# A change to a kernel

A Trainium2 kernel in raw Bass. Each change is traced through the code before it is run; then its result is given, and at the end why.

## The inputs

From the reference program:

~~~python
D_MODEL = 1024
BATCH = 1
SEQ = 512
DEPTH = 1
N_MOD = 6
EPS = 1e-6
GM_CHUNK = 128
GM_HEAD = 128
GM_GROUPS = D_MODEL // GM_HEAD
GM_WIDTH = GM_GROUPS * GM_HEAD
SSM_INNER = 2 * D_MODEL
SSM_HEAD_DIM = 64
SSM_HEADS = SSM_INNER // SSM_HEAD_DIM
SSM_GROUPS = 8
SSM_STATE = 128
SSM_CONV = 4
SSM_CHUNK = 128
CONV_DIM = SSM_INNER + 2 * SSM_GROUPS * SSM_STATE
D_FF = 4 * D_MODEL
IN_SIZES = (GM_WIDTH, GM_WIDTH, SSM_INNER, CONV_DIM, SSM_HEADS, D_MODEL, D_MODEL)
IN_WIDTH = sum(IN_SIZES)
CHUNK = 64
D_MIX = D_MODEL
D_POOL = D_MIX // 2
POOL_WINDOWS = (2, 4, 8, 16)
N_POOL_GROUPS = len(POOL_WINDOWS)
POOL_GROUP = D_POOL // N_POOL_GROUPS
D_RWKV = D_MIX - D_POOL
RWKV_HEAD = 64
N_RWKV_HEADS = D_RWKV // RWKV_HEAD
DECAY_LORA = 64
AAA_LORA = 64
D_SHIFT = 3 * D_RWKV + DECAY_LORA + AAA_LORA
D_IN = 2 * D_POOL + D_SHIFT + D_RWKV
NORM_EPS = 1e-6
GN_EPS = 64e-5
_drawn_inputs = setup_inputs
def setup_inputs(seed=0):
    out = dict(first_inputs(seed))
    for name, value in second_inputs(seed + 1).items():
        if name != "x":
            out[name + "_2"] = value
    return out
def setup_inputs(seed=0):
    import zlib
    import numpy as np
    out = dict(_drawn_inputs(seed))
    spreads = {}
    factors = {'b_mod': 2.683,
     'gm_norm_w': 8.0,
     'gm_bs': 3.859,
     'conv_b': 8.0,
     'd_skip': 5.315,
     'ssm_norm_w': 5.3,
     'pool_scale_2': 3.527,
     'a0_2': 3.133,
     'k_k_2': 6.323,
     'gn_gain_2': 3.035,
     'gn_bias_2': 7.32}
    for name, (base, spread) in spreads.items():
        noise = np.random.default_rng([zlib.crc32(name.encode()), seed]).standard_normal(out[name].shape)
        drawn = base * np.exp(spread * noise) if base else spread * noise
        out[name] = jnp.asarray(drawn.astype(out[name].dtype))
    for name, factor in factors.items():
        out[name] = (out[name] * factor).astype(out[name].dtype)
    return out
~~~

## The kernel

This version passes the check below. Parts that the changes do not touch are left out, as marked.

~~~python
from contextlib import ExitStack
import concourse.bass as bass
from concourse import mybir
F32 = mybir.dt.float32
F32R = mybir.dt.float32r
BF16 = mybir.dt.bfloat16
U8 = mybir.dt.uint8
ALU = mybir.AluOpType
ACTF = mybir.ActivationFunctionType
P = 128
EM05 = 0.6065306597126334
T = 512
NC = 4
D = 1024
KT = 8
NEG = -1.0e30
DONE = object()
BLOCKS = (1, 2)
OFF = dict(u=0, v=1024, z=2048, x=4096, b=6144, c=7168, dt=8192, ga=8224, gb=9248)
OFF2 = dict(ua=0, ga=512, r=1024, k=1536, v=2048, lr=2560, gb=2688)
WINDOWS = [[("k", 0), ("r", 0), ("v", 0), ("gb", 0), ("ua", 0)],
           [("k", 1), ("r", 1), ("v", 1), ("ga", 0), ("gb", 1), ("ua", 1)],
# ... lines 23 to 26 left out
def build_program(nc, A, out, blocks):
    ctx = ExitStack()
    def sb(name, shape, dt=F32, c=ctx):
        return c.enter_context(nc.sbuf_tensor(name, shape, dt))
    def sem(name):
        return ctx.enter_context(nc.semaphore(name))
    def region(kb, *tensors):
        with ExitStack() as c:
            if kb:
                sb(f"pad_{tensors[0][0]}", [P, kb * 256], F32, c)
            return [sb(*t, c=c) for t in tensors]
    XT = sb("XT", [P, KT, T])
    ident = sb("ident", [P, P])
# ... lines 40 to 48 left out
    small = sb("small", [P, 64])
# ... lines 50 to 52 left out
    wlo = [sb(f"wlo{i}", [P, KT, 128], F32R) for i in range(3)]
    Hh = sb("Hh", [P, KT, T], F32R)
    Hl = sb("Hl", [P, KT, T], F32R)
    tmp = [sb(f"tmp{i}", [P, T]) for i in range(3)]
    acc = sb("acc", [P, T])
    rb = sb("rb", [P, T])
    EPS, GEPS, warm = small[:, 0:1], small[:, 1:2], small[:, 60:61]
    YB, = region(0, ("YB", [P, 16, T]))
    V, = region(32, ("V", [P, NC, D]))
    mbuf = region(32, *((f"mbuf{i}", [P, KT, P]) for i in range(4)))
    cfb = region(48, *((f"cfb{j}", [P, T]) for j in range(6)))
    YA, = region(48, ("YA", [P, KT, T]))
# ... lines 65 to 74 left out
    CF = [stemps[0:6], cfb]
# ... lines 76 to 78 left out
    GA, = region(82, ("GA", [P, KT, T]))
    GB, = region(32, ("GB", [P, KT, T]))
# ... lines 81 to 85 left out
    wm = region(32, *((f"wm{i}", [P, KT, 256]) for i in range(4)))
    wm += region(73, *((f"wm{i}", [P, KT, 256]) for i in range(4, 8)))
    macc, = region(105, ("macc", [P, 256]))
    mrow, = region(68, ("mrow", [1, 1024]))
    names2 = [("KR0", [P, 2, T]), ("KR1", [P, 2, T]), ("bt0", [P, T]), ("bt1", [P, T]),
              ("kt0", [P, T]), ("kt1", [P, T]), ("VT", [P, T]), ("Vn", [P, T]), ("Bn", [P, T]), ("Kn", [P, T]),
              ("KA", [P, 4, 2, 2, 64]), ("QG", [P, 2, 4, 2, 64]), ("Pb", [P, 8, P]), ("Sb", [P, 8, P]),
              ("CS", [P, 9, 64]), ("Rp", [P, 8, 64])]
    names2 += [(n, [P, T]) for n in ("Ln", "Xx", "Tt", "AU", "RB", "RK", "Ww")]
    names2 += [(f"wk{i}", [P, T]) for i in range(5)]
    names2 += [("Y", [P, KT, T]), ("YT", [P, T]), ("GT", [P, T]), ("BO0", [P, T]), ("BO1", [P, T])]
    names2 += [(f"pad{i}", [P, T + 16]) for i in range(3)]
    names2 += [("LR", [P, T]), ("WU", [P, T]), ("PW", [P, T]), ("bd", [P, P]), ("fx0", [P, 32]), ("fx1", [P, 32]),
               ("rc", [P, 16]), ("omka", [P, 4]), ("mt", [P, P]), ("id64", [P, 64]), ("rs", [P, T])]
    names2 += [(f"msk{i}", [P, 64], U8) for i in range(9)]
    Z = {n[0]: t for n, t in zip(names2, region(0, *names2))}
    Y = Z["Y"]
    WSG, WA, WCS, WIP, WK = (Z[f"wk{i}"] for i in range(5))
    WKK, WR = acc, rb
    MX = [Z[f"msk{q}"] for q in range(6)]
    M_LO, M_SU, M_U = (Z[f"msk{q}"] for q in (6, 7, 8))
    OT, = region(0, ("OT", [P, 2, D]))
    PS = ctx.enter_context(nc.psum_tensor("PS", [P, 8, T], F32))
    BK = [PS[:, i, :] for i in range(8)]
    where, fill1, fill2 = {}, [], []
    vec = lambda name: A[name].rearrange("a (n p) -> (a n) p", p=P)
    vec1 = lambda name: A[name].rearrange("(n p) -> n p", p=P)
    def put(fill, tile, at, name, ap, n):
        fill.append((pr[tile][at:at + n, :], ap))
        where[name] = (tile, at)
        return at + n
# ... lines 117 to 131 left out
    def colr(name, m, n):
        tile, r0 = where[name]
        return (pcA, pcB, pcC)[tile][:, r0 + m:r0 + m + n]
    def col(name, m):
        return colr(name, m, 1)
    def cw(tap, tile):
        return pcA[:, tap * 32 + tile:tap * 32 + tile + 1]
    def cols(w, c0, n=128, k0=0, kt=KT):
        return w[k0 * 128:(k0 + kt) * 128, c0:c0 + n].rearrange("(k p) n -> p k n", p=P)
    W_IN, W_MOD, W2 = A["w_in"][0], A["w_mod"][0], A["w_in_2"][0]
    tiles, tile0 = [], {}
    def weight(name, *aps):
        tile0[name] = len(tiles)
        tiles.extend(aps)
# ... lines 146 to 164 left out
            weight(("f1", 16 * f + m), cols(A["w_ff1"][0], (16 * f + m) * 128))
        for m in range(8):
            weight(("f2", 8 * f + m), cols(A["w_ff2"][0], m * 128, k0=16 * f), cols(A["w_ff2"][0], m * 128, k0=16 * f + 8))
    weight(("lr", 0), cols(W2, OFF2["lr"]))
    for n, m in ORDER2:
        weight((n + "2", m), cols(W2, OFF2[n] + m * 128))
    for m in range(8):
        weight(("o7", m), cols(A["w_out_2"][0], m * 128, kt=7))
    weight(("o8", 0), A["w_out_2"][0][7 * 128:8 * 128, :].rearrange("p (m n) -> p m n", n=P))
    NT = len(tiles)
    def last_tile(name):
        return tile0[name] + (2 if name[0] == "f2" else 1)
    N_PAR2 = 16 * 11
    N_BC, N_WS, N_W2 = N_PAR2 + 64, N_PAR2 + 80, N_PAR2 + 128
    s_const, s_par, s_x, s_par2 = sem("s_const"), sem("s_par"), sem("s_x"), sem("s_par2")
# ... lines 180 to 182 left out
    s_whi, s_wlo, s_tile = sem("s_whi"), sem("s_wlo"), sem("s_tile")
# ... lines 184 to 199 left out
    s_xt, s_sq, s_acc, s_sums, s_sqrt, s_rstd = (sem(n) for n in ("s_xt", "s_sq", "s_acc", "s_sums", "s_sqrt", "s_rstd"))
    s_diag, s_spread, s_nb = sem("s_diag"), sem("s_spread"), sem("s_nb")
    s_relu, s_f2 = sem("s_relu"), sem("s_relu2")
    s_hi, s_lo = sem("s_split_hi"), sem("s_split_lo")
    B_YA, B_B2, B_B1, B_MX, B_H2, B_FF, B_H3, B_Y = 8, 16, 24, 32, 40, 48, 80, 88
    s_m2, s_xr, s_x2 = sem("s_masks"), sem("s_x_row"), sem("s_x2")
# ... lines 206 to 210 left out
    s_id, s_gr, s_gc, s_avc, s_avd = (sem(n) for n in ("s_id", "s_gram", "s_gcopy", "s_av_act", "s_av_dve"))
    s_lw, s_ww, s_lx, s_xx = (sem(n) for n in ("s_lw", "s_ww", "s_lx", "s_xx"))
    s_q, s_qa, s_qd, s_p, s_pv, s_pe = (sem(n) for n in ("s_q", "s_q_act", "s_q_dve", "s_p", "s_p_act", "s_p_dve"))
    s_s, s_sc, s_sb, s_y, s_yc = (sem(n) for n in ("s_s", "s_sc", "s_sb", "s_y", "s_yc"))
    s_gm, s_gmd, s_gs, s_gn = (sem(n) for n in ("s_gm", "s_gmd", "s_gs", "s_gn"))
    s_gt, s_pu, s_pg, s_pm, s_py = (sem(n) for n in ("s_gt", "s_pool_u", "s_pool_g", "s_pool_m", "s_pool_y"))
    s_xo, s_xg = sem("s_xo"), sem("s_xg")
    s_ott, s_ot, s_out = sem("s_out_turned"), sem("s_ot"), [sem("s_out0"), sem("s_out1")]
    ring, freed_by = {}, [(s_pc, 5)] * 3
    def turn(name, sm, value, bank=None):
        b = len(ring) % 3 if bank is None else bank
        ring[name] = (BK[b], *freed_by[b])
        freed_by[b] = (sm, value)
    turn(("dt", 0), s_dta, 1)
# ... lines 225 to 253 left out
    turn(("spread", 0), s_nb, 8)
    for f in range(2):
        for m in range(16):
            turn(("f1", 16 * f + m), s_relu, 16 * f + m + 1)
        for m in range(8):
            turn(("f2", 8 * f + m), s_xt, 8 + 8 * f + m + 1)
    turn(("sums", 1), s_sqrt, 2)
    turn(("sums", 2), s_rstd, 3)
    turn(("spread", 1), s_nb, 16)
    turn(("spread", 2), s_xr, 1)
    padn, shiftn, nt2 = {("lr", 0): 1}, {("lr", 0): 1}, 0
    for f in range(4):
        for n, m in ([("ua", f - 1)] if f else []) + [("k", f), ("r", f), ("v", f)] + ([("ua", 3)] if f == 3 else []):
            padn[(n + "2", m)] = len(padn) + 1
        for n in ("k", "r", "v"):
            shiftn[(n + "2", f)] = len(shiftn) + 1
    def turn2(name, sm, value):
        nonlocal nt2
        turn(name, sm, value, nt2 % 2)
        nt2 += 1
    turn2(("lr", 0), s_pad, 1)
    for f, window in enumerate(WINDOWS):
        turn(("dw", f), s_sgm, 2 * f + 1, 2)
        turn(("da", f), s_sgm, 2 * f + 2, 2)
        turn(("hk", f), s_ks, f + 1, 2)
        turn(("hv", f), s_bo, f + 1, 2)
        if f > 0:
            turn(("pm", f - 1), s_py, f, 2)
        for n, m in window:
            name = (n + "2", m)
            if n == "ga":
                turn2(name, s_pg, m + 1)
            elif n == "gb":
                turn2(name, s_gt, m + 1)
            else:
                turn2(name, s_pad, padn[name])
    turn(("pm", 3), s_py, 4, 2)
    for m in range(8):
        turn2(("o7", m), s_xo, m + 1)
    for m in range(8):
        turn(("o8", m), s_xo, 8 + m + 1, m % 3)
    turn(("sums", 3), s_sqrt, 4, 2)
    pads = {("lr", 0): (1, (s_m2, 16 + 3))}
    for f in range(4):
        pads[("k2", f)] = (0, (s_pu, f - 1) if f > 1 else (s_shift, shiftn[("v2", 0)]) if f else (s_m2, 16 + 3))
        pads[("r2", f)] = (1, (s_pu, f - 1) if f > 1 else (s_shift, shiftn[("r2", 0)]) if f else (s_shift, 1))
        pads[("v2", f)] = (0, (s_shift, shiftn[("k2", f)]))
        pads[("ua2", f)] = (2, (s_pu, f) if f else (s_m2, 16 + 3))
    def pad_of(name):
        return Z[f"pad{pads[name][0]}"]
    def pad_free(name):
        return pads[name][1]
# ... lines 306 to 310 left out
    DT, AA, CU, NCU, EC, WE, EL, SC = (dts[:, i, :] for i in range(8))
    def sp_program(sp):
        def load(t):
            if t >= 3:
                sp.wait_ge(s_wlo, t - 2)
            kt = tiles[t].shape[1]
            sp.dma_start(raw[t % 3][:, 0:kt, :], tiles[t]).then_inc(s_raw[t % 3], 16)
        def load_mod(q):
            if q < 4:
                sp.wait_ge(s_modc, 1)
            else:
                sp.wait_ge(s_mac, q - 3)
            sp.dma_start(mbuf[q % 4][:, :, :], cols(W_MOD, (16 + q) * 128)).then_inc(s_mraw[q % 4], 16)
        for to, ap in fill1:
            sp.dma_start(to, ap).then_inc(s_par, 16)
        for c in range(NC):
            sp.dma_start(xnat[:, c, :], A["x"][0, c * 128:(c + 1) * 128, :]).then_inc(s_x, 16)
        for i in range(8):
            sp.dma_start(wm[i][:, :, :], cols(W_MOD, i * 256, 256)).then_inc(s_wm[i], 16)
        for t in range(3):
            load(t)
        for to, ap in fill2:
            sp.dma_start(to, ap).then_inc(s_par2, 16)
        sp.wait_ge(s_pc, 5)
        for i, name in enumerate(("dt_bias", "a_log", "d_skip")):
            sp.dma_start(bc[:, i, :], A[name].to_broadcast([P, 32])).then_inc(s_par2, 16)
        sp.dma_start(bsb[:, :, :], A["gm_bs"].rearrange("a g i -> a (g i)").to_broadcast([P, D])
                     .rearrange("p (g i) -> p g i", g=KT)).then_inc(s_par2, 16)
        mod_after = {tile0[("cv", q)] + 2: q for q in range(32)}
        for t in range(3, NT):
            load(t)
            if t in mod_after:
                load_mod(mod_after[t])
            if t == tile0[("u", 0)] + 2:
                sp.wait_ge(s_yb, 16)
                sp.dma_start(wraw[:, :, :], A["gm_ws"][0].rearrange("g i j -> i g j")).then_inc(s_par2, 16)
            if t == tile0[("lr", 0)] + 2:
                sp.wait_ge(s_xt, 24)
                sp.dma_start(Z["WU"][0:64, :], A["w_up_2"][0]).then_inc(s_par2, 16)
                sp.dma_start(Z["WU"][64:128, :], A["a_up_2"][0]).then_inc(s_par2, 16)
                sp.dma_start(Z["PW"][:, :].rearrange("p (g d) -> p g d", g=4),
                             A["pool_w_2"][0].rearrange("g c d -> c g d")).then_inc(s_par2, 16)
        for c in range(NC):
            sp.wait_ge(s_ot, 2 * c + 2)
            sp.dma_start(out[0, c * 128:(c + 1) * 128, :], OT[:, c % 2, :]).then_inc(s_out[c % 2], 16)
        sp.wait_ge(s_out[0], 32)
        sp.wait_ge(s_out[1], 32)
    LEVELS = [1, 2, 4, 8, 16, 32]
    N_C0 = 16 + 3 + 4 + 2 + 4 + 9 + 2
    N_BD = N_C0 + 3
    N_MSK = N_BD + 6 * 6 + 3 * 3
    def pool_program(pool):
        pool.memset(ident[:, :], 0.0).then_inc(s_const, 1)
        pool.wait_ge(s_const, 1)
        pool.affine_select(out=ident[:, :], in_=ident[:, :], compare_op=ALU.not_equal, fill=1.0, base=0,
# ... lines 366 to 368 left out
        pool.affine_select(out=triu[:, :], in_=ones[:, :], compare_op=ALU.is_ge, fill=0.0, base=0,
                           pattern=[[1, P]], channel_multiplier=-1).then_inc(s_const, 1)
        pool.tensor_copy(identb[:, :], ident[:, :]).then_inc(s_const, 1)
        pool.memset(maskb[:, :], 0.0).then_inc(s_const, 1)
        pool.wait_ge(s_const, 6)
# ... lines 374 to 385 left out
                pool.tensor_tensor(w[:, 0:n, :], w[:, 0:n, :], w[:, n:2 * n, :], ALU.add).then_inc(s_pool, 1)
                own += 1
            pool.wait_ge(s_pool, own)
            if q >= 2:
                pool.wait_ge(s_mtot, q - 1)
            pool.tensor_tensor(mac[q % 2][:, :], w[:, 0, :], w[:, 1, :], ALU.add).then_inc(s_mac, 1)
        pool.wait_ge(s_tile, last_tile(("f2", 15)))
        pool.wait_ge(s_xt, 24)
        n2 = 0
        def m2(ins):
            nonlocal n2
            ins.then_inc(s_m2, 1)
            n2 += 1
        for i in range(16):
# ... lines 400 to 442 left out
        for m8, base, step, mult in ((M_LO, -1, -1, 1), (M_SU, -1, 1, -1), (M_U, 0, 1, -1)):
# ... lines 444 to 452 left out
    def pe_program(pe):
        side, main = [iter(())], [iter(())]
        def step():
            next(side[0], DONE)
            next(main[0], DONE)
        def drain():
            for _ in side[0]:
                pass
        def gemm(name, xh, xl, base=None, at=(), order=None):
            bank, fs, fv = ring[name]
            pe.wait_ge(fs, fv)
            first, end = tile0[name], last_tile(name)
            for t in range(first, end):
                s = t % 3
                kt = tiles[t].shape[1]
                pe.wait_ge(s_whi, t + 1)
                pe.wait_ge(s_wlo, t + 1)
                for k in (order or range(kt)):
                    kk = (t - first) * KT + k
                    at_k = order.index(k) if order else kk
                    if base is not None:
                        pe.wait_ge(s_hi, base + at_k + 1)
                        pe.wait_ge(s_lo, base + at_k + 1)
                    pe.matmul(bank[:, :], whi[s][:, k, :], xh[:, kk, :], start=kk == 0, stop=False)
                    pe.matmul(bank[:, :], whi[s][:, k, :], xl[:, kk, :], start=False, stop=False)
                    last = pe.matmul(bank[:, :], wlo[s][:, k, :], xh[:, kk, :], start=False,
                                     stop=t == end - 1 and k == (order or range(kt))[-1])
                    if k == (order or range(kt))[-1]:
                        last.then_inc(s_tile, 1)
                    if k in at:
                        step()
            return bank
# ... lines 485 to 497 left out
        bk = BK[7]
# ... lines 499 to 543 left out
        def ssd(g):
            F = CF[g % 2]
# ... lines 546 to 615 left out
        def mod_total(q):
            bank, fs, fv = ring[("mod", q)]
            pe.wait_ge(fs, fv)
            pe.wait_ge(s_mac, q + 1)
            pe.matmul(bank[:, 0:1], mac[q % 2][:, :], ones[:, 0:1], start=True, stop=True).then_inc(s_mtot, 1)
# ... lines 621 to 634 left out
        def v_turn(m):
            bank, fs, fv = ring[("vt", m)]
            pe.wait_ge(fs, fv)
            pe.wait_ge(s_vg, m + 1)
            for c in range(NC):
                tr = pe.transpose(bank[:, c * 128:(c + 1) * 128], tmp[m % 3][:, c * 128:(c + 1) * 128], ident[:, :])
            tr.then_inc(s_vt, 1)
# ... lines 642 to 654 left out
        def sgu(m):
            if m == 0:
                pe.wait_ge(s_vn, 1)
                pe.wait_ge(s_wsT, 2)
            if m >= 2:
                pe.wait_ge(s_sgq, m - 1)
            for c in range(NC):
                ms = pe.matmul(BK[3 + m % 2][:, c * 128:(c + 1) * 128], V[:, c, m * 128:(m + 1) * 128], wsT[:, m, :],
                               start=True, stop=True)
            ms.then_inc(s_sg, 1)
# ... lines 665 to 680 left out
        def sums(n, src, sq, ac):
            bank, fs, fv = ring[("sums", n)]
            pe.wait_ge(fs, fv)
            pe.wait_ge(s_sq, sq)
            pe.wait_ge(s_acc, ac)
            for c in range(NC):
                ms = pe.matmul(bank[:, c:c + 1], src[:, c * 128:(c + 1) * 128], ones[:, 0:1], start=True, stop=True)
            ms.then_inc(s_sums, 1)
        def spread(n, src):
            bank, fs, fv = ring[("spread", n)]
            pe.wait_ge(fs, fv)
            pe.wait_ge(s_diag, n + 1)
            pe.matmul(bank[:, :], ones[:, :], src[:, :], start=True, stop=True).then_inc(s_spread, 1)
# ... lines 694 to 702 left out
        bd = Z["bd"]
        spread(1, acc)
        spread(2, rb)
        def low_rank(f, q, name):
            bank, fs, fv = ring[(name, f)]
            pe.wait_ge(fs, fv)
            pe.matmul(bank[:, :], Z["WU"][q:q + 64, f * 128:(f + 1) * 128], Z["LR"][q:q + 64, :],
                      start=True, stop=True).then_inc(s_dw, 1)
        def head_sums(name, src):
            bank, fs, fv = ring[name]
            pe.wait_ge(fs, fv)
            pe.matmul(bank[:, :], bd[:, :], src[:, :], start=True, stop=True).then_inc(s_hs, 1)
        def pooled(m):
            bank, fs, fv = ring[("pm", m)]
            pe.wait_ge(fs, fv)
            pe.wait_ge(s_pu, m + 1)
            pe.matmul(bank[:, :], Z["PW"][:, m * 128:(m + 1) * 128], WKK[:, :], start=True, stop=True).then_inc(s_pm, 1)
        def prep(f):
            late = 4 if f == 0 else 0
            for s in range(8 * len(WINDOWS[f])):
# ... lines 723 to 730 left out
                    pe.wait_ge(s_kq, f + 1)
                    pe.wait_ge(s_m2, N_BD)
                    head_sums(("hk", f), tmp[1])
                if s == 31:
                    pe.wait_ge(s_rec, f + 1)
                    head_sums(("hv", f), WR)
                if s == 41 and f > 0:
                    pooled(f - 1)
                yield
        HALF = [slice(0, 64), slice(64, 128)]
        QUADS = [(par, h) for par in range(2) for h in range(2)]
        def rwkv(f):
            KR, bt, kt = Z[f"KR{f % 2}"], Z[f"bt{f % 2}"], Z[f"kt{f % 2}"]
            Vn, Bn, Kn, KA, QG = (Z[n] for n in ("Vn", "Bn", "Kn", "KA", "QG"))
# ... lines 745 to 749 left out
            def gram(left):
                for j in range(4):
                    for par, h in QUADS:
                        c = 2 * j + par
                        ms = pe.matmul(BK[3 + h][HALF[par], j * 128:(j + 1) * 128], left[HALF[h], c * 64:(c + 1) * 64],
                                       KR[HALF[h], :, c * 64:(c + 1) * 64], start=True, stop=True)
                ms.then_inc(s_gr, 1)
            def natural(src):
                for j in range(4):
                    ms = pe.transpose(BK[7][:, j * 128:(j + 1) * 128], src(j), ident[:, :])
                ms.then_inc(s_nt, 1)
# ... lines 761 to 881 left out
            pe.wait_ge(s_yc, f + 1)
            pe.matmul(BK[7][:, :], bd[:, :], YT[:, :], start=True, stop=True).then_inc(s_gm, 1)
            yield
            pe.wait_ge(s_gs, 2 * f + 1)
            pe.wait_ge(s_gmd, f + 1)
            pe.matmul(BK[7][:, :], bd[:, :], Ww[:, :], start=True, stop=True).then_inc(s_gm, 1)
            yield
            yield
        ALL = range(KT)
# ... lines 891 to 893 left out
            for n, m in WINDOWS[f]:
                gemm((n + "2", m), Hh, Hl, None, ALL)
            drain()
            side[0] = rwkv(f)
        step()
        pooled(3)
        for m in range(KT):
            gemm(("o7", m), Hh, Hl, B_Y, ALL, K7)
        drain()
        t = tile0[("o8", 0)]
        s = t % 3
        pe.wait_ge(s_whi, t + 1)
        pe.wait_ge(s_wlo, t + 1)
        pe.wait_ge(s_hi, B_Y + 8)
        pe.wait_ge(s_lo, B_Y + 8)
        for m in range(KT):
            bank, fs, fv = ring[("o8", m)]
            pe.wait_ge(fs, fv)
            pe.matmul(bank[:, :], whi[s][:, m, :], Hh[:, 7, :], start=True, stop=False)
            pe.matmul(bank[:, :], whi[s][:, m, :], Hl[:, 7, :], start=False, stop=False)
            pe.matmul(bank[:, :], wlo[s][:, m, :], Hh[:, 7, :], start=False, stop=True).then_inc(s_tile, 1)
        sums(3, acc, 32, 28)
        for c in range(NC):
            for q in range(2):
                i = 2 * c + q
                bk = BK[3 + i % 4]
                if c == 0:
                    pe.wait_ge(s_xg, 4 * q + 4)
                if i == 0:
                    pe.wait_ge(s_gn, 4)
                if i >= 4:
                    pe.wait_ge(s_ot, i - 3)
                for j in range(4):
                    m = q * 4 + j
                    tr = pe.transpose(bk[:, j * 128:(j + 1) * 128], XT[:, m, c * 128:(c + 1) * 128], ident[:, :])
                tr.then_inc(s_ott, 1)
    def act_program(act):
        side, main = [iter(())], [iter(())]
        def step(n=1):
            for _ in range(n):
                next(side[0], DONE)
                next(main[0], DONE)
        def drain():
            for _ in side[0]:
                pass
        def hi(t):
            if t >= NT:
                return
            s = t % 3
            kt = tiles[t].shape[1]
            act.wait_ge(s_raw[s], 16 * (t // 3 + 1))
            if t >= 3:
                act.wait_ge(s_tile, t - 2)
            act.activation(whi[s][:, 0:kt, :], raw[s][:, 0:kt, :], ACTF.Copy).then_inc(s_whi, 1)
        def slot(name):
            for t in range(tile0[name], last_tile(name)):
                hi(t + 2)
        def bank_of(name):
            act.wait_ge(s_tile, last_tile(name))
            return ring[name][0]
        act.wait_ge(s_x, 64)
        for c in range(NC):
            act.activation(xs[:, c, :], xnat[:, c, :], ACTF.Square, accum_out=small[:, 4 + c:5 + c]).then_inc(s_rx, 1)
        act.wait_ge(s_rx, 4)
        act.wait_ge(s_pc, 3)
        act.activation(small[:, 4:8], small[:, 4:8], ACTF.Sqrt, bias=EPS, scale=1.0 / D).then_inc(s_rx, 1)
        act.wait_ge(s_pc, 1)
        act.activation(cact[:, :], colr("c", 0, 8), ACTF.Silu).then_inc(s_cact, 1)
# ... lines 962 to 1016 left out
        def gate_z(i):
            g, j = divmod(i, 2)
            bank = bank_of(("z", i))
            if g >= 2:
                act.wait_ge(s_zt, 4 * g - 4)
            act.activation(CF[g % 2][4 + j][:, :], bank[:, :], ACTF.Tanh, scale=0.5).then_inc(s_ct, 1)
# ... lines 1023 to 1072 left out
        def v_copy(m):
            act.wait_ge(s_vt, m + 1)
            act.activation(V[:, :, m * 128:(m + 1) * 128], c3(ring[("vt", m)][0][:, :]), ACTF.Copy).then_inc(s_v, 1)
# ... lines 1076 to 1134 left out
        def square(m, xt, ac):
            act.wait_ge(s_xt, xt)
            if m == 0:
                act.activation(acc[:, :], XT[:, 0, :], ACTF.Square).then_inc(s_sq, 1)
            else:
                if m >= 4:
                    act.wait_ge(s_acc, ac + m - 3)
                act.activation(tmp[m % 3][:, :], XT[:, m, :], ACTF.Square).then_inc(s_sq, 1)
# ... lines 1143 to 1168 left out
                    act.wait_ge(s_tile, last_tile(("f2", 7)))
# ... lines 1170 to 1192 left out
                act.wait_ge(s_tile, last_tile(("f2", 15)))
# ... lines 1194 to 1196 left out
        def pad_in(name):
            bank = bank_of(name)
            act.wait_ge(*pad_free(name))
            act.activation(pad_of(name)[:, 16:], bank[:, :], ACTF.Copy).then_inc(s_pad, 1)
        def gate_a(m):
            bank = bank_of(("ga2", m))
            act.wait_ge(s_py, m)
            act.activation(tmp[2][:, :], bank[:, :], ACTF.Silu).then_inc(s_pg, 1)
        def gate_b(m):
            bank = bank_of(("gb2", m))
            act.wait_ge(s_gn, m)
            act.activation(Z["GT"][:, :], bank[:, :], ACTF.Silu).then_inc(s_gt, 1)
        L = EM05
        def low_rank(f, i):
            act.wait_ge(s_dw, 2 * f + i + 1)
            act.wait_ge(s_rec, f)
            act.wait_ge(s_pc, 6)
            act.activation((WSG, WA)[i][:, :], ring[(("dw", "da")[i], f)][0][:, :], ACTF.Sigmoid,
                           bias=col(("w0_2", "a0_2")[i], f)).then_inc(s_sgm, 1)
# ... lines 1216 to 1259 left out
        def natural(f, i, dst):
            act.wait_ge(s_nt, 4 * f + i + 1)
            if i == 0:
                act.wait_ge(s_y, f)
            act.activation(dst, BK[7][:, :], ACTF.Copy).then_inc(s_nat, 1)
        def rwkv(f):
# ... lines 1266 to 1321 left out
            act.wait_ge(s_y, f + 1)
            act.wait_ge(s_gn, f)
            act.activation(Z["YT"][:, :].rearrange("p (j a t) -> p a j t", j=4, a=2), pair(5), ACTF.Copy).then_inc(s_yc, 1)
            yield
            act.wait_ge(s_gmd, f + 1)
            act.activation(Z["Ww"][:, :], Z["YT"][:, :], ACTF.Square).then_inc(s_gs, 1)
            yield
            act.wait_ge(s_gm, 2 * f + 2)
            act.activation(Z["Ww"][:, :], BK[7][:, :], ACTF.Sqrt, bias=GEPS, scale=1.0 / 64).then_inc(s_gs, 1)
            yield
            yield
        def tile_steps(name, n):
            for k in range(n):
                step()
                if k == 2:
                    slot(name)
# ... lines 1338 to 1346 left out
        def y_hi(m):
            act.wait_ge(s_py, m + 1) if m < 4 else act.wait_ge(s_gn, m - 3)
            act.activation(Hh[:, m, :], Y[:, m, :], ACTF.Copy).then_inc(s_hi, 1)
        act.wait_ge(s_tile, last_tile(("ga2", 3)))
        for m in K7:
            y_hi(m)
        for m in range(KT):
            tile_steps(("o7", m), 7)
        drain()
        y_hi(7)
        for m in range(KT):
            act.wait_ge(s_xo, 8 + m + 1)
            if m == 0:
                act.activation(acc[:, :], XT[:, 0, :], ACTF.Square).then_inc(s_sq, 1)
            else:
                if m >= 4:
                    act.wait_ge(s_acc, 21 + m - 3)
                act.activation(tmp[m % 3][:, :], XT[:, m, :], ACTF.Square).then_inc(s_sq, 1)
            act.wait_ge(s_sq, 24 + m + 1)
            act.activation(XT[:, m, :], XT[:, m, :], ACTF.Copy, scale=col("final_gain_2", m)).then_inc(s_xg, 1)
        act.activation(warm, EPS, ACTF.Sqrt).then_inc(s_act, 1)
        act.wait_ge(s_sums, 4)
        act.activation(small[:, 24:28], ring[("sums", 3)][0][:, 0:4], ACTF.Sqrt, bias=EPS,
                       scale=1.0 / D).then_inc(s_sqrt, 1)
        for c in range(NC):
            for q in range(2):
                i = 2 * c + q
                act.wait_ge(s_ott, i + 1)
                if i == 0:
                    act.wait_ge(s_rstd, 5)
                    act.wait_ge(s_lo, B_Y + 8)
                if c >= 2 and q == 0:
                    act.wait_ge(s_out[c % 2], 16 * (c // 2))
                act.activation(OT[:, c % 2, q * 512:(q + 1) * 512], BK[3 + i % 4][:, :], ACTF.Copy,
                               scale=small[:, 24 + c:25 + c]).then_inc(s_ot, 1)
    def dve_program(v):
        side, main = [iter(())], [iter(())]
        nown = 0
        def own(ins):
            nonlocal nown
            ins.then_inc(s_dve, 1)
            nown += 1
        def step(n=1):
            for _ in range(n):
                next(side[0], DONE)
                next(main[0], DONE)
        def drain():
            for _ in side[0]:
                pass
        def lo(t):
            if t >= NT:
                return
            s = t % 3
            kt = tiles[t].shape[1]
            v.wait_ge(s_whi, t + 1)
            if t >= 3:
                v.wait_ge(s_tile, t - 2)
            v.tensor_tensor(wlo[s][:, 0:kt, :], raw[s][:, 0:kt, :], whi[s][:, 0:kt, :].bitcast(F32),
                            ALU.subtract).then_inc(s_wlo, 1)
        def slot(name):
            for t in range(tile0[name], last_tile(name)):
                lo(t + 2)
        def bank_of(name):
            v.wait_ge(s_tile, last_tile(name))
            return ring[name][0]
        def split_lo(dst, src, hi):
            return v.tensor_tensor(dst, src, hi.bitcast(F32), ALU.subtract)
        def cols_of(i, dst, n, scale):
            v.tensor_scalar(dst[:, 0:n], BK[i][:, 0:n], scale, None, ALU.mult).then_inc(s_pc, 1)
# ... lines 1416 to 1507 left out
        def gate_z(i):
            g, j = divmod(i, 2)
            F = CF[g % 2][4 + j]
            v.wait_ge(s_ct, 6 * g + 5 + j)
            v.scalar_tensor_tensor(out=F[:, :], in0=F[:, :], scalar=1.0, in1=ring[("z", i)][0][:, :], op0=ALU.add,
                                   op1=ALU.mult).then_inc(s_F, 1)
        def mod_total(q):
            v.wait_ge(s_mtot, q + 1)
            v.tensor_tensor(modc[:, 16 + q:17 + q], ring[("mod", q)][0][:, 0:1], colr("b_mod", 16 + q, 1),
                            ALU.add).then_inc(s_mcol, 1)
# ... lines 1518 to 1623 left out
        def sgu(m):
            q = tmp[2]
            v.wait_ge(s_sg, m + 1)
            if m > 0:
                v.wait_ge(s_ya, m)
            v.scalar_tensor_tensor(out=c3(q[:, :]), in0=c3(BK[3 + m % 2][:, :]), scalar=col("gm_norm_w", m),
                                   in1=bsb[:, m, :].unsqueeze(1).to_broadcast([P, NC, P]), op0=ALU.mult,
                                   op1=ALU.add).then_inc(s_sgq, 1)
            v.wait_ge(s_ug, m + 1)
            v.wait_ge(s_sgq, m + 1)
            v.tensor_tensor(YA[:, m, :], q[:, :], tmp[m % 2][:, :], ALU.mult).then_inc(s_ya, 1)
# ... lines 1635 to 1672 left out
        def add_square(to, b, sq, ac):
            v.wait_ge(s_sq, sq)
            if ac > 1:
                v.wait_ge(s_acc, ac - 1)
            v.tensor_tensor(to[:, :], to[:, :], b[:, :], ALU.add).then_inc(s_acc, 1)
# ... lines 1678 to 1686 left out
        def diag(n, q, at):
            v.tensor_tensor(c3(q[:, :]), ident[:, :].unsqueeze(1).to_broadcast([P, NC, P]),
                            small[:, at:at + 4].unsqueeze(2).to_broadcast([P, NC, P]), ALU.mult).then_inc(s_diag, 1)
# ... lines 1690 to 1737 left out
        v.tensor_tensor(sc4(1), ring[("sums", 2)][0][:, 0:4], sc4(0), ALU.mult).then_inc(s_rstd, 1)
# ... lines 1739 to 1751 left out
        def x_scaled(m):
            v.wait_ge(s_xr, 1)
            v.scalar_tensor_tensor(out=XT[:, m, :], in0=XT[:, m, :], scalar=col("final_norm_w", m), in1=Z["YT"][:, :],
                                   op0=ALU.mult, op1=ALU.mult).then_inc(s_x2, 1)
        own(v.tensor_scalar(Z["omka"][:, :], colr("k_a_2", 0, 4), -1.0, 1.0, ALU.mult, ALU.add))
        v.wait_ge(s_m2, N_C0)
        def shift(name, tile, dst):
            b, d = pad_of(name), tmp[0]
            v.wait_ge(s_pad, padn[name])
            if shiftn[name] > 1:
                v.wait_ge(s_shift, shiftn[name] - 1)
            own(v.tensor_tensor(d[:, :], b[:, 15:T + 15], b[:, 16:], ALU.subtract))
            v.wait_ge(s_dve, nown)
            v.scalar_tensor_tensor(out=dst[:, :], in0=d[:, :], scalar=col("shift_mu_2", tile), in1=b[:, 16:],
                                   op0=ALU.mult, op1=ALU.add).then_inc(s_shift, 1)
        def prep(f):
# ... lines 1768 to 1771 left out
            for s in range(8 * len(WINDOWS[f])):
# ... lines 1773 to 1847 left out
                    x_scaled((1, 3, 4, 5, 34, 35, 36, 37).index(s))
                if f > 0:
                    if 34 <= s < 34 + f:
                        pool_sum(f - 1, s - 34)
                    if s == 39:
                        pool_mean(f - 1)
                    if s == 43:
                        pool_y(f - 1)
                if f == 3 and s >= 49 and s < 53:
                    pool_sum(3, s - 49)
                if f == 3 and s == 54:
                    pool_mean(3)
                yield
        def masked(dst, mask, src):
            return v.copy_predicated(two(dst[:, :]), mask[:, :].unsqueeze(1).unsqueeze(1).to_broadcast([P, 2, 4, 64]), src)
        def rwkv(f):
# ... lines 1864 to 1870 left out
            own(masked(Xx, MX[0], grams[:, :, :, 0, :]))
            masked(Z["RB"], M_U, grams[:, :, :, 1, :]).then_inc(s_gc, 1)
            v.wait_ge(s_gr, 4 * f + 2)
            masked(Z["Ln"], M_LO, pair(5)).then_inc(s_gc, 1)
            for i in range(3):
                yield
            v.wait_ge(s_gr, 4 * f + 3)
            own(masked(Z["AU"], M_SU, grams[:, :, :, 0, :]))
            masked(Z["RK"], M_U, grams[:, :, :, 1, :]).then_inc(s_gc, 1)
            for i in range(2):
                yield
# ... lines 1882 to 1909 left out
                    v.tensor_tensor(Z["Rp"][:, :, :].rearrange("p (j a) t -> p a j t", a=2), pair(3),
                                    KR[:, 1, :].rearrange("p (j a t) -> p a j t", j=4, a=2), ALU.add).then_inc(s_pe, 1)
# ... lines 1912 to 1933 left out
        def pool_pads(m):
            return (Z["pad2"], Z["pad0"], Z["pad1"])
        def pool_sum(m, i):
            b, *others = pool_pads(m)
            src = b if i == 0 else others[(i - 1) % 2]
            n = 1 << i
            if i == 0:
                v.wait_ge(s_pad, padn[("ua2", m)])
                v.wait_ge(s_shift, shiftn[("v2", min(m + 1, 3))])
            else:
                v.wait_ge(s_dve, nown)
            own(v.tensor_tensor(others[i % 2][:, 16:], src[:, 16:], src[:, 16 - n:T + 16 - n], ALU.add))
        def pool_mean(m):
            b, *others = pool_pads(m)
            src, n, q = others[m % 2], 2 << m, WKK
            v.wait_ge(s_dve, nown)
            v.wait_ge(s_keys, min(m + 2, 4))
            v.wait_ge(s_pm, m)
            own(v.scalar_tensor_tensor(out=q[:, :], in0=src[:, 16:], scalar=1.0 / n, in1=b[:, 16:], op0=ALU.mult,
                                       op1=ALU.subtract))
            v.wait_ge(s_dve, nown)
            own(v.tensor_tensor(q[:, 0:n - 1], src[:, 16:16 + n - 1], Z["rc"][:, 0:n - 1], ALU.mult))
            v.wait_ge(s_dve, nown)
            v.tensor_tensor(q[:, 0:n - 1], q[:, 0:n - 1], b[:, 16:16 + n - 1], ALU.subtract).then_inc(s_pu, 1)
        def pool_y(m):
            v.wait_ge(s_pm, m + 1)
            v.wait_ge(s_pg, m + 1)
            v.scalar_tensor_tensor(out=Y[:, m, :], in0=ring[("pm", m)][0][:, :], scalar=col("pool_scale_2", m),
                                   in1=tmp[2][:, :], op0=ALU.mult, op1=ALU.mult).then_inc(s_py, 1)
        def tile_steps(name, n):
            for k in range(n):
                step()
                if k == 4:
                    slot(name)
# ... lines 1968 to 1975 left out
        pool_y(3)
        def y_lo(m, at):
            v.wait_ge(s_hi, B_Y + at + 1)
            split_lo(Hl[:, m, :], Y[:, m, :], Hh[:, m, :]).then_inc(s_lo, 1)
        for at, m in enumerate(K7):
            y_lo(m, at)
        for m in range(KT):
            tile_steps(("o7", m), 7)
            bank = bank_of(("o7", m))
            v.wait_ge(s_x2, m + 2)
            v.tensor_tensor(XT[:, m, :], XT[:, m, :], bank[:, :], ALU.add).then_inc(s_xo, 1)
        drain()
        y_lo(7, 7)
        for m in range(KT):
            v.wait_ge(s_tile, NT + m)
            v.wait_ge(s_xo, m + 1)
            v.tensor_tensor(XT[:, m, :], XT[:, m, :], ring[("o8", m)][0][:, :], ALU.add).then_inc(s_xo, 1)
            if m > 0:
                add_square(acc, tmp[m % 3], 24 + m + 1, 21 + m)
        v.wait_ge(s_sqrt, 4)
        v.reciprocal(small[:, 24:28], small[:, 24:28]).then_inc(s_rstd, 1)
    with ctx:
        sp_program(nc.sync)
        pool_program(nc.gpsimd)
        pe_program(nc.tensor)
        act_program(nc.scalar)
        dve_program(nc.vector)
_INS = [
# ... lines 2004 to 2008 left out
_OUTS = [((1, 512, 1024), "float32")]
def kernel(**inputs):
# ... lines 2011 to 2016 left out
    for name in _INS:
        a = _np.ascontiguousarray(inputs[name])
        arrays[f"in_{name}_dram"] = a
        args[name] = nc.dram_tensor(f"in_{name}_dram", a.shape, _mybir.dt.from_np(a.dtype), kind="ExternalInput").ap()
    outs = []
    for i, (shape, dtype) in enumerate(_OUTS):
        dt = _mybir.dt.from_np(_np.dtype(dtype))
        outs.append(nc.dram_tensor(f"out_{i}_dram", shape, dt, kind="ExternalOutput").ap())
# ... lines 2025 to 2028 left out
~~~

## The check

Each version is built for the chip and then run in the instruction-level simulator with its race detector on. The run must end, and the outputs must be finite and agree with the reference within bounds. A version can fail by a data race, a semaphore race, a deadlock, NaN or inf, wrong values, a read of memory that it has not written, or a refusal by the build. The simulator fills memory that was never written with NaN and refuses most reads of bytes that still belong to an earlier tile.

## Change 1, to the kernel above

~~~diff
--- before.py
+++ after.py
@@ -89,13 +89,15 @@
     mrow, = region(68, ("mrow", [1, 1024]))
     names2 = [("KR0", [P, 2, T]), ("KR1", [P, 2, T]), ("bt0", [P, T]), ("bt1", [P, T]),
               ("kt0", [P, T]), ("kt1", [P, T]), ("VT", [P, T]), ("Vn", [P, T]), ("Bn", [P, T]), ("Kn", [P, T]),
-              ("KA", [P, 4, 2, 2, 64]), ("QG", [P, 2, 4, 2, 64]), ("Pb", [P, 8, P]), ("Sb", [P, 8, P]),
-              ("CS", [P, 9, 64]), ("Rp", [P, 8, 64])]
-    names2 += [(n, [P, T]) for n in ("Ln", "Xx", "Tt", "AU", "RB", "RK", "Ww")]
+              ("KA", [P, 4, 2, 2, 64]), ("QG", [P, 2, 4, 2, 64]), ("Rp", [P, 8, 64])]
+    names2 += [(n, [P, T]) for n in ("Xx", "Tt", "Ww")]
     names2 += [(f"wk{i}", [P, T]) for i in range(5)]
     names2 += [("Y", [P, KT, T]), ("YT", [P, T]), ("GT", [P, T]), ("BO0", [P, T]), ("BO1", [P, T])]
+    names2 += [("LR", [P, T]), ("WU", [P, T]), ("PW", [P, T])]
+    names2 += [("Pb", [P, 8, P]), ("Sb", [P, 8, P]), ("CS", [P, 9, 64])]
+    names2 += [(n, [P, T]) for n in ("Ln", "AU", "RB", "RK")]
     names2 += [(f"pad{i}", [P, T + 16]) for i in range(3)]
-    names2 += [("LR", [P, T]), ("WU", [P, T]), ("PW", [P, T]), ("bd", [P, P]), ("fx0", [P, 32]), ("fx1", [P, 32]),
+    names2 += [("bd", [P, P]), ("fx0", [P, 32]), ("fx1", [P, 32]),
                ("rc", [P, 16]), ("omka", [P, 4]), ("mt", [P, P]), ("id64", [P, 64]), ("rs", [P, T])]
     names2 += [(f"msk{i}", [P, 64], U8) for i in range(9)]
     Z = {n[0]: t for n, t in zip(names2, region(0, *names2))}
@@ -104,7 +106,7 @@
     WKK, WR = acc, rb
     MX = [Z[f"msk{q}"] for q in range(6)]
     M_LO, M_SU, M_U = (Z[f"msk{q}"] for q in (6, 7, 8))
-    OT, = region(0, ("OT", [P, 2, D]))
+    OT, = region(0, ("OT", [P, NC, D]))
     PS = ctx.enter_context(nc.psum_tensor("PS", [P, 8, T], F32))
     BK = [PS[:, i, :] for i in range(8)]
     where, fill1, fill2 = {}, [], []
@@ -168,9 +170,11 @@
     weight(("lr", 0), cols(W2, OFF2["lr"]))
     for n, m in ORDER2:
         weight((n + "2", m), cols(W2, OFF2[n] + m * 128))
-    for m in range(8):
+    for m in range(6):
         weight(("o7", m), cols(A["w_out_2"][0], m * 128, kt=7))
-    weight(("o8", 0), A["w_out_2"][0][7 * 128:8 * 128, :].rearrange("p (m n) -> p m n", n=P))
+    weight(("o8", 0), A["w_out_2"][0][7 * 128:8 * 128, 0:768].rearrange("p (m n) -> p m n", n=P))
+    for m in (6, 7):
+        weight(("o7", m), cols(A["w_out_2"][0], m * 128))
     NT = len(tiles)
     def last_tile(name):
         return tile0[name] + (2 if name[0] == "f2" else 1)
@@ -214,8 +218,8 @@
     s_s, s_sc, s_sb, s_y, s_yc = (sem(n) for n in ("s_s", "s_sc", "s_sb", "s_y", "s_yc"))
     s_gm, s_gmd, s_gs, s_gn = (sem(n) for n in ("s_gm", "s_gmd", "s_gs", "s_gn"))
     s_gt, s_pu, s_pg, s_pm, s_py = (sem(n) for n in ("s_gt", "s_pool_u", "s_pool_g", "s_pool_m", "s_pool_y"))
-    s_xo, s_xg = sem("s_xo"), sem("s_xg")
-    s_ott, s_ot, s_out = sem("s_out_turned"), sem("s_ot"), [sem("s_out0"), sem("s_out1")]
+    s_xo, s_xg, s_o8 = sem("s_xo"), sem("s_xg"), sem("s_o8")
+    s_ott, s_ot, s_od, s_out = sem("s_out_turned"), sem("s_ot_act"), sem("s_ot_dve"), sem("s_out")
     ring, freed_by = {}, [(s_pc, 5)] * 3
     def turn(name, sm, value, bank=None):
         b = len(ring) % 3 if bank is None else bank
@@ -257,10 +261,10 @@
             turn(("f1", 16 * f + m), s_relu, 16 * f + m + 1)
         for m in range(8):
             turn(("f2", 8 * f + m), s_xt, 8 + 8 * f + m + 1)
-    turn(("sums", 1), s_sqrt, 2)
-    turn(("sums", 2), s_rstd, 3)
-    turn(("spread", 1), s_nb, 16)
-    turn(("spread", 2), s_xr, 1)
+    turn(("sums", 1), s_sqrt, 2, 1)
+    turn(("sums", 2), s_rstd, 3, 2)
+    turn(("spread", 1), s_nb, 16, 1)
+    turn(("spread", 2), s_xr, 1, 2)
     padn, shiftn, nt2 = {("lr", 0): 1}, {("lr", 0): 1}, 0
     for f in range(4):
         for n, m in ([("ua", f - 1)] if f else []) + [("k", f), ("r", f), ("v", f)] + ([("ua", 3)] if f == 3 else []):
@@ -275,10 +279,10 @@
     for f, window in enumerate(WINDOWS):
         turn(("dw", f), s_sgm, 2 * f + 1, 2)
         turn(("da", f), s_sgm, 2 * f + 2, 2)
+        if f > 1:
+            turn(("pm", f - 2), s_py, f - 1, 2)
         turn(("hk", f), s_ks, f + 1, 2)
         turn(("hv", f), s_bo, f + 1, 2)
-        if f > 0:
-            turn(("pm", f - 1), s_py, f, 2)
         for n, m in window:
             name = (n + "2", m)
             if n == "ga":
@@ -287,11 +291,14 @@
                 turn2(name, s_gt, m + 1)
             else:
                 turn2(name, s_pad, padn[name])
+    turn(("pm", 2), s_py, 3, 2)
     turn(("pm", 3), s_py, 4, 2)
-    for m in range(8):
+    for m in range(6):
         turn2(("o7", m), s_xo, m + 1)
-    for m in range(8):
-        turn(("o8", m), s_xo, 8 + m + 1, m % 3)
+    for m in range(6):
+        turn(("o8", m), s_xo, 6 + m + 1, m % 3)
+    turn(("o7", 6), s_xo, 13, 0)
+    turn(("o7", 7), s_xo, 14, 1)
     turn(("sums", 3), s_sqrt, 4, 2)
     pads = {("lr", 0): (1, (s_m2, 16 + 3))}
     for f in range(4):
@@ -345,16 +352,16 @@
                 sp.wait_ge(s_yb, 16)
                 sp.dma_start(wraw[:, :, :], A["gm_ws"][0].rearrange("g i j -> i g j")).then_inc(s_par2, 16)
             if t == tile0[("lr", 0)] + 2:
-                sp.wait_ge(s_xt, 24)
+                sp.wait_ge(s_relu, 1)
                 sp.dma_start(Z["WU"][0:64, :], A["w_up_2"][0]).then_inc(s_par2, 16)
                 sp.dma_start(Z["WU"][64:128, :], A["a_up_2"][0]).then_inc(s_par2, 16)
                 sp.dma_start(Z["PW"][:, :].rearrange("p (g d) -> p g d", g=4),
                              A["pool_w_2"][0].rearrange("g c d -> c g d")).then_inc(s_par2, 16)
         for c in range(NC):
-            sp.wait_ge(s_ot, 2 * c + 2)
-            sp.dma_start(out[0, c * 128:(c + 1) * 128, :], OT[:, c % 2, :]).then_inc(s_out[c % 2], 16)
-        sp.wait_ge(s_out[0], 32)
-        sp.wait_ge(s_out[1], 32)
+            sp.wait_ge(s_ot, c + 1)
+            sp.wait_ge(s_od, c + 1)
+            sp.dma_start(out[0, c * 128:(c + 1) * 128, :], OT[:, c, :]).then_inc(s_out, 16)
+        sp.wait_ge(s_out, 16 * NC)
     LEVELS = [1, 2, 4, 8, 16, 32]
     N_C0 = 16 + 3 + 4 + 2 + 4 + 9 + 2
     N_BD = N_C0 + 3
@@ -389,8 +396,7 @@
             if q >= 2:
                 pool.wait_ge(s_mtot, q - 1)
             pool.tensor_tensor(mac[q % 2][:, :], w[:, 0, :], w[:, 1, :], ALU.add).then_inc(s_mac, 1)
-        pool.wait_ge(s_tile, last_tile(("f2", 15)))
-        pool.wait_ge(s_xt, 24)
+        pool.wait_ge(s_relu, 1)
         n2 = 0
         def m2(ins):
             nonlocal n2
@@ -734,8 +740,10 @@
                 if s == 31:
                     pe.wait_ge(s_rec, f + 1)
                     head_sums(("hv", f), WR)
-                if s == 41 and f > 0:
-                    pooled(f - 1)
+                if s == 8 and f > 1:
+                    pooled(f - 2)
+                if s == 50:
+                    pooled(2)
                 yield
         HALF = [slice(0, 64), slice(64, 128)]
         QUADS = [(par, h) for par in range(2) for h in range(2)]
@@ -897,7 +905,7 @@
             side[0] = rwkv(f)
         step()
         pooled(3)
-        for m in range(KT):
+        for m in range(6):
             gemm(("o7", m), Hh, Hl, B_Y, ALL, K7)
         drain()
         t = tile0[("o8", 0)]
@@ -906,27 +914,31 @@
         pe.wait_ge(s_wlo, t + 1)
         pe.wait_ge(s_hi, B_Y + 8)
         pe.wait_ge(s_lo, B_Y + 8)
-        for m in range(KT):
+        for m in range(6):
             bank, fs, fv = ring[("o8", m)]
             pe.wait_ge(fs, fv)
             pe.matmul(bank[:, :], whi[s][:, m, :], Hh[:, 7, :], start=True, stop=False)
             pe.matmul(bank[:, :], whi[s][:, m, :], Hl[:, 7, :], start=False, stop=False)
-            pe.matmul(bank[:, :], wlo[s][:, m, :], Hh[:, 7, :], start=False, stop=True).then_inc(s_tile, 1)
-        sums(3, acc, 32, 28)
+            last = pe.matmul(bank[:, :], wlo[s][:, m, :], Hh[:, 7, :], start=False, stop=True)
+            last.then_inc(s_tile if m == 5 else s_o8, 1)
+        def turned(c, q):
+            bk = BK[(3, 4, 5, 6)[c]] if q == 0 else BK[(7, 0, 1, 3)[c]]
+            for j in range(4):
+                m = q * 4 + j
+                tr = pe.transpose(bk[:, j * 128:(j + 1) * 128], XT[:, m, c * 128:(c + 1) * 128], ident[:, :])
+            tr.then_inc(s_ott, 1)
+        gemm(("o7", 6), Hh, Hl)
+        pe.wait_ge(s_gn, 4)
+        pe.wait_ge(s_xg, 4)
         for c in range(NC):
-            for q in range(2):
-                i = 2 * c + q
-                bk = BK[3 + i % 4]
-                if c == 0:
-                    pe.wait_ge(s_xg, 4 * q + 4)
-                if i == 0:
-                    pe.wait_ge(s_gn, 4)
-                if i >= 4:
-                    pe.wait_ge(s_ot, i - 3)
-                for j in range(4):
-                    m = q * 4 + j
-                    tr = pe.transpose(bk[:, j * 128:(j + 1) * 128], XT[:, m, c * 128:(c + 1) * 128], ident[:, :])
-                tr.then_inc(s_ott, 1)
+            turned(c, 0)
+        gemm(("o7", 7), Hh, Hl)
+        sums(3, acc, 32, 34)
+        pe.wait_ge(s_xg, 8)
+        for c in range(NC):
+            if c == 3:
+                pe.wait_ge(s_ot, 1)
+            turned(c, 1)
     def act_program(act):
         side, main = [iter(())], [iter(())]
         def step(n=1):
@@ -1350,12 +1362,13 @@
         act.wait_ge(s_tile, last_tile(("ga2", 3)))
         for m in K7:
             y_hi(m)
-        for m in range(KT):
+        for m in range(6):
             tile_steps(("o7", m), 7)
         drain()
         y_hi(7)
-        for m in range(KT):
-            act.wait_ge(s_xo, 8 + m + 1)
+        slot(("o8", 0))
+        for m in range(KT):
+            act.wait_ge(s_xo, 6 + m + 1)
             if m == 0:
                 act.activation(acc[:, :], XT[:, 0, :], ACTF.Square).then_inc(s_sq, 1)
             else:
@@ -1368,17 +1381,10 @@
         act.wait_ge(s_sums, 4)
         act.activation(small[:, 24:28], ring[("sums", 3)][0][:, 0:4], ACTF.Sqrt, bias=EPS,
                        scale=1.0 / D).then_inc(s_sqrt, 1)
+        act.wait_ge(s_rstd, 5)
         for c in range(NC):
-            for q in range(2):
-                i = 2 * c + q
-                act.wait_ge(s_ott, i + 1)
-                if i == 0:
-                    act.wait_ge(s_rstd, 5)
-                    act.wait_ge(s_lo, B_Y + 8)
-                if c >= 2 and q == 0:
-                    act.wait_ge(s_out[c % 2], 16 * (c // 2))
-                act.activation(OT[:, c % 2, q * 512:(q + 1) * 512], BK[3 + i % 4][:, :], ACTF.Copy,
-                               scale=small[:, 24 + c:25 + c]).then_inc(s_ot, 1)
+            act.wait_ge(s_ott, c + 1)
+            act.activation(OT[:, c, 0:512], BK[3 + c][:, :], ACTF.Copy, scale=small[:, 24 + c:25 + c]).then_inc(s_ot, 1)
     def dve_program(v):
         side, main = [iter(())], [iter(())]
         nown = 0
@@ -1851,8 +1857,10 @@
                         pool_sum(f - 1, s - 34)
                     if s == 39:
                         pool_mean(f - 1)
-                    if s == 43:
-                        pool_y(f - 1)
+                if s == 12 and f > 1:
+                    pool_y(f - 2)
+                if s == 53:
+                    pool_y(2)
                 if f == 3 and s >= 49 and s < 53:
                     pool_sum(3, s - 49)
                 if f == 3 and s == 54:
@@ -1979,21 +1987,34 @@
             split_lo(Hl[:, m, :], Y[:, m, :], Hh[:, m, :]).then_inc(s_lo, 1)
         for at, m in enumerate(K7):
             y_lo(m, at)
-        for m in range(KT):
+        for m in range(6):
             tile_steps(("o7", m), 7)
             bank = bank_of(("o7", m))
             v.wait_ge(s_x2, m + 2)
             v.tensor_tensor(XT[:, m, :], XT[:, m, :], bank[:, :], ALU.add).then_inc(s_xo, 1)
         drain()
         y_lo(7, 7)
-        for m in range(KT):
-            v.wait_ge(s_tile, NT + m)
-            v.wait_ge(s_xo, m + 1)
-            v.tensor_tensor(XT[:, m, :], XT[:, m, :], ring[("o8", m)][0][:, :], ALU.add).then_inc(s_xo, 1)
+        slot(("o8", 0))
+        for m in range(KT):
+            if m < 6:
+                v.wait_ge(s_o8, min(m, 4) + 1)
+                if m == 5:
+                    v.wait_ge(s_tile, last_tile(("o8", 0)))
+                v.wait_ge(s_xo, m + 1)
+                bank = ring[("o8", m)][0]
+            else:
+                bank = bank_of(("o7", m))
+                v.wait_ge(s_x2, m + 2)
+            v.tensor_tensor(XT[:, m, :], XT[:, m, :], bank[:, :], ALU.add).then_inc(s_xo, 1)
             if m > 0:
                 add_square(acc, tmp[m % 3], 24 + m + 1, 21 + m)
         v.wait_ge(s_sqrt, 4)
         v.reciprocal(small[:, 24:28], small[:, 24:28]).then_inc(s_rstd, 1)
+        v.wait_ge(s_rstd, 5)
+        for c in range(NC):
+            v.wait_ge(s_ott, 4 + c + 1)
+            v.tensor_scalar(OT[:, c, 512:1024], BK[(7, 0, 1, 3)[c]][:, :], small[:, 24 + c:25 + c], None,
+                            ALU.mult).then_inc(s_od, 1)
     with ctx:
         sp_program(nc.sync)
         pool_program(nc.gpsimd)
~~~

### Trace

1. Diff inventory, in order.
- `names2`: Pb, Sb, CS, Ln, AU, RB and RK move behind LR, WU and PW; the pads follow them.
- `OT` becomes `[P, NC, D]`.
- Weights: six `o7` tiles of kt=7, one `o8` of 768 columns, then `o7` 6 and 7 with kt=8.
- Semaphores: `s_o8` and `s_od` are new; `s_out` becomes a single one.
- Ring: explicit banks for sums and spread 1 and 2; `pm` moves later; `o7`/`o8` are rearranged.
- `sp` and `pool` wait for `s_relu` 1.
- `pooled` and `pool_y` move to later steps.
- The PE, ACT and DVE tails are rewritten, including `sums(3, acc, 32, 34)`.

2. Layout, in KiB. KR0 and KR1 take 0 to 8, bt0 through Kn 8 to 24, KA 24 to 28, QG 28 to 32, Rp 32 to 34. Xx, Tt and Ww end at 40, wk at 50, Y at 66, YT to BO1 at 74. LR, WU and PW are 74 to 80, Pb and Sb 80 to 88, CS ends at 90.25, Ln through RK at 98.25. The pads end at 104.4375 and `bd` starts there. The old order also put `bd` at 104.4375, so the total is unchanged. `GA` is 82 to 98 and `GB` 32 to 48, so WU, PW and the pads miss both.

3. Is the earlier start at `s_relu` 1 safe? WU and PW at 76 to 80, and the Pool set-up writes, now occur during the feed-forward part. What else lies there, and the full list of Pool's targets, is in left-out lines (pool_program and the region lines). Nothing printed shows a conflict, and nothing is charged here.

4. `OT` is now 4 x 1024 x 4 bytes = 16 KiB, covering KR0 through kt1. Are those still read? ACT writes OT only after `act.wait_ge(s_ott, c + 1)`, and PE's transposes follow `pe.wait_ge(s_gn, 4)`, which rwkv(3) ends with. DVE's half waits for `s_ott` 5 to 8. With one slot per c, no write of OT needs an output DMA to finish, so the removed `s_out` wait is not missed. The final wait is 64 = 4 x 16, the full count for all four DMAs.

5. Moved pooling. `pooled(f - 2)` at step 8 and `pool_y(f - 2)` at step 12 pair up; `pm` 0 and 1 come in windows 2 and 3. Steps 50 and 53 handle `pm` 2 before `pool_mean(3)` at 54, which waits `s_pm` 3. PE and DVE both put it before `pm` 3. WKK must survive from `pool_mean(f - 1)` until the next window's step 8; what prep writes into WKK meanwhile is left out, as are the last two windows' lists, so this cannot be settled from the text.

6. Tile counts in the tail. `o8` is tile NT-3, and `o7` 6 and 7 are NT-2 and NT-1. `tile_steps` for `o7` 5 (tile NT-4) converts NT-2, and `slot(("o8", 0))` converts NT-1, which waits `s_tile` NT-3, given when tile NT-4 is done. Thus both `gemm(("o7", 6))` and `gemm(("o7", 7))` get their weights. PE gives `s_o8` five increments and the sixth matmul group gives `s_tile`; DVE's `min(m, 4) + 1` asks at most 5 and for m=5 also `last_tile(("o8", 0))` = NT-2. These meet.

7. Banks. `o8` m uses m % 3; bank 0 is freed from m=3 at `s_xo` 10, bank 1 from m=4 at 11, bank 2 from m=5 at 12. `o7` 6 and 7 and sums 3 inherit exactly these. DVE's second loop gives 7 through 14, so `o7` 6 is consumed at 13 and `o7` 7 at 14. ACT's `6 + m + 1` matches. The second-half transposes use banks 7, 0, 1 and 3; `s_xg` 8 implies `s_xo` 14, freeing 0 and 1, and `s_ot` 1 frees 3. The Trainium skill's PSUM page requires engines to be kept off one bank and quadrant at once; these waits do that for this tail.

8. Does `sums(3, acc, 32, 34)` have 34 increments to wait for? It waits `pe.wait_ge(s_acc, ac)` with ac = 34. The DVE loop runs `add_square(acc, tmp[m % 3], 24 + m + 1, 21 + m)` for m = 1 to 7, and each call does one `.then_inc(s_acc, 1)`. For m=1 it waits `s_acc` 21, for m=4 24, for m=7 27. ACT's reuse of `tmp[m % 3]` at m=4 waits `21 + 1` = 22, meaning the add for m=1 is the 22nd increment.

9. Could the base before this loop be larger than 21, through left-out lines? The old `sums(3, acc, 32, 28)` had to cover the m=7 add. With a base of 27, which is what 34 would need, all of ACT's waits 22 to 25 would already be met, letting it overwrite tmp before the add read it, and PE's wait for 28 would pass after the first of seven adds to acc. That version passes the race detector, so the base is 21: three rounds of seven, agreeing with 24 = 3 x 8 squares. The final value is 21 + 7 = 28.

10. The diff adds no `s_acc` increment: its `add_square` call is unchanged context, and the m=6 and m=7 trips are the same seven calls as before. PE therefore stops at 34 with the semaphore at 28. `s_sums` stays at 3, so ACT holds at `act.wait_ge(s_sums, 4)`; `s_sqrt` 4 never comes, so DVE holds before its reciprocal; `s_rstd` 5 and all of `s_ot` and `s_od` fail to arrive, and SP waits at `sp.wait_ge(s_ot, c + 1)`. Nothing can move PE on, since the adds are all issued and finished.

11. `turned(c, 0)` before the sums still runs: `s_xg` 4 needs only the first four columns. So the halt comes late, after four transposes of output have been made, with no output row stored.

12. Weighing. The stall at `s_acc` is certain on every schedule and occurs at the end of the run. Earlier possible trouble is the overlap of step 3 and the life of WKK in step 5, both resting on left-out lines and neither shown to fail. The forecast is that the simulator stops with the engines blocked, PE at `s_acc` >= 34.

Verdict before the run: it deadlocks (chance of passing: 4 in 100).

### Result

The version deadlocked.

~~~text
DeadlockException: Deadlock detected!
simulate(): machine quiescent with 41 timeline(s) still parked — deadlock:
  core 0 I-11766: parked on SemWait { wait: SyncWait { sync_type: semaphore, id: 179, ant_name: Some("s_acc"), wait_mode: sem_ge_imm, wait_value: Some(34), wait_reg: None }, receive_overhead_ns: 29 }
  core 0 I-14012: parked on SemWait { wait: SyncWait { sync_type: semaphore, id: 180, ant_name: Some("s_sums"), wait_mode: sem_ge_imm, wait_value: Some(4), wait_reg: None }, receive_overhead_ns: 8 }
~~~

## Trying a fix

Steps 8 to 10 found this fault: the message parks PE on `s_acc` at 34, from `sums(3, acc, 32, 34)`, and ACT on `s_sums` at 4 behind it. The count reaches only 28, so the repair restores 28 as the last argument.

~~~diff
--- before.py
+++ after.py
@@ -934,5 +934,5 @@
             turned(c, 0)
         gemm(("o7", 7), Hh, Hl)
-        sums(3, acc, 32, 34)
+        sums(3, acc, 32, 28)
         pe.wait_ge(s_xg, 8)
         for c in range(NC):
~~~

With 28 the wait is met by the seventh add and by no earlier one, so PE goes on to the sums and the second-half transposes, and the counts for `s_sums`, `s_sqrt`, `s_rstd`, `s_ot` and `s_od` all meet. The risk is a second fault that the stall hid: the early start at `s_relu` 1 and the life of WKK rest on left-out lines. The race detector reported neither before the halt, which weighs for a pass. Chance of passing: 85 in 100.

The patched version passed the check.

The run confirms that 28 is reachable and that no second fault stops the simulator check. The patch cures the fault: PE now waits for the seventh add to `acc`, neither earlier nor later, and it gives up no part of the change. The early `s_relu` 1 start and the moved pooling passed only together with the rest, so neither is proven alone; the patched version was not run on a chip.

## Why change 1 failed

The rule comes from the code and the message: a wait must be reachable by the increments issued. Before the change `sums(3, acc, 32, 28)` asked for exactly the last add, so PE could neither stall nor read `acc` too soon. A chip would hang too (not run); the Trainium skill's page on debugging hangs lists unsatisfiable semaphore waits as a cause.

The trace in hindsight. The forecast was right, and Steps 8 to 10 reached the real cause. The printed waits of `add_square`, 21 for m = 1 to 27 for m = 7, support their base; the earlier rounds themselves are partly left out.

Step 11 is false in "after four transposes of output have been made": four `turned(c, 0)` calls each issue four `pe.transpose` instructions, so 16 are issued.

The doubts of Steps 3 and 5, about the earlier set-up writes and the life of WKK, rested on left-out lines. The patched version keeps both changes, so neither fails the simulator check; on a chip this is not run.

To carry over. When a tail is rewritten and a semaphore threshold changes with it, add up the increments issued before that wait, from the running base, and compare the sum with the new number.
